# A change to a kernel

A Trainium2 kernel in Tile for eight cores. Each change is traced through the code before it is run; then its result is given, and at the end why.

## The inputs

From the reference program:

~~~python
D_MODEL = 1024
BATCH = 1
SEQ = 256
DEPTH = 2
N_EVEN = (DEPTH + 1) // 2
N_ODD = DEPTH // 2
A_QK_DIM = 64
A_V_DIM = 2 * A_QK_DIM
A_WIDTH = D_MODEL // 2
A_HEADS = A_WIDTH // A_V_DIM
ROPE_DIM = A_QK_DIM // 4
ROPE_THETA = 500000.0
Q_BLOCK = 128
B_WIDTH = D_MODEL // 2
B_HEADS = 8
B_HEAD_DIM = B_WIDTH // B_HEADS
CONV_WIDTH = 4
LRU_C = 8.0
IN_WIDTH = 3 * A_WIDTH + 2 * B_WIDTH
POOL_WINDOWS = (2, 4, 8, 16)
POOL_GROUPS = len(POOL_WINDOWS)
POOL_GROUP_DIM = D_MODEL // POOL_GROUPS
FFN_DIM = 2816
N_EXPERTS = 8
TOP_K = 2
EXPERT_DIM = 3584
NORM_EPS = 1e-6
SUBLN_EPS = 1e-5
kernel_name = "hybrid_diffattn_rglru_pool_moe"
~~~

The reference program's inputs, by name, type and shape, before any split over the cores:

~~~text
x: bfloat16 [1, 256, 1024]
ln_mix_even: bfloat16 [1, 1024]
w_in_even: bfloat16 [1, 1024, 2560]
lam_q1: bfloat16 [1, 64]
lam_k1: bfloat16 [1, 64]
lam_q2: bfloat16 [1, 64]
lam_k2: bfloat16 [1, 64]
subln_g: bfloat16 [1, 128]
conv_w: bfloat16 [1, 4, 512]
conv_b: bfloat16 [1, 512]
rg_wa: bfloat16 [1, 8, 64, 64]
rg_ba: bfloat16 [1, 8, 64]
rg_wx: bfloat16 [1, 8, 64, 64]
rg_bx: bfloat16 [1, 8, 64]
rg_lam: bfloat16 [1, 512]
w_out_even: bfloat16 [1, 1024, 1024]
ln_ffn_even: bfloat16 [1, 1024]
ffn_wg: bfloat16 [1, 1024, 2816]
ffn_wu: bfloat16 [1, 1024, 2816]
ffn_wd: bfloat16 [1, 2816, 1024]
ln_mix_odd: bfloat16 [1, 1024]
pool_w: bfloat16 [1, 4, 256, 256]
pool_scale: bfloat16 [1, 1024]
ln_ffn_odd: bfloat16 [1, 1024]
router_w: bfloat16 [1, 1024, 8]
moe_wg: bfloat16 [1, 8, 1024, 3584]
moe_wu: bfloat16 [1, 8, 1024, 3584]
moe_wd: bfloat16 [1, 8, 3584, 1024]
final_g: bfloat16 [1024]
~~~

## The kernel

This version passes the check below. Parts that the changes do not touch are left out, as marked.

~~~python
import ml_dtypes
import numpy as np
from concourse import bass, mybir
BF = mybir.dt.bfloat16
F16 = mybir.dt.float16
F32 = mybir.dt.float32
U32 = mybir.dt.uint32
ACTF = mybir.ActivationFunctionType
ALU = mybir.AluOpType
AXX = mybir.AxisListType.X
GROUPS = [list(range(8))]
ALLAX = ("core_a", "core_b", "hbm")
# ... lines 13 to 32 left out
def _tables():
    bf = lambda a: a.astype(ml_dtypes.bfloat16)
    h16 = lambda a: a.astype(np.float16).view(ml_dtypes.bfloat16)
    inv = 500000.0 ** (-np.arange(0, 16, 2, dtype=np.float32) / 16.0)
    ang = np.arange(256, dtype=np.float32)[:, None] * inv[None, :]
    cs = np.zeros((128, 2, 256), np.float32)
    cs[:, 0, :] = 1.0
    for m in (0, 64):
        cs[m : m + 8, 0, :] = np.cos(ang).T
        cs[m + 8 : m + 16, 0, :] = np.cos(ang).T
        cs[m : m + 8, 1, :] = np.sin(ang).T
        cs[m + 8 : m + 16, 1, :] = np.sin(ang).T
    ident = np.eye(128, dtype=np.float32)
    rot = np.zeros((128, 128), np.float32)
# ... lines 47 to 50 left out
    upper = np.triu(np.ones((128, 128), np.float32), 1)
    iota = np.tile(np.arange(256, dtype=np.float32), (128, 1))
    ta = np.concatenate([bf(ident), h16(ident)], axis=1)
    tb = np.concatenate([h16(rot), h16(cs.reshape(128, 512))], axis=1)
    tu = np.concatenate([bf(upper), bf(iota)], axis=1)
    q = np.arange(128)[:, None]
    k = np.arange(256)[None, :]
    dyn = []
    for b in range(2):
        dyn.append(h16(cs[:, :, b * 128 : (b + 1) * 128].reshape(128, 256) * 0.125))
        dyn.append(bf(np.where(k <= q + 128 * b, 0.0, -1e30).astype(np.float32)))
    dyn = np.concatenate(dyn, axis=1)
    cf = np.zeros((8, 4, 32), np.float32)
# ... lines 64 to 70 stand in the diff
    out = outs[0]
    pid = nc.partition_id()
    ta_np, tb_np, tu_np, dyn_np, cf_np = _tables()
    ta_d = nc.inline_tensor(ta_np, name="ta_t")
    tb_d = nc.inline_tensor(tb_np, name="tb_t")
    tu_d = nc.inline_tensor(tu_np, name="tu_t")
    dyn_d = nc.inline_tensor(dyn_np, name="dyn_t")
    cf_d = nc.inline_tensor(cf_np, name="cf_t")
    h128 = (pid // 2) * 128
    b128 = (pid % 2) * 128
    SYNC = mybir.DependencyInfo(mybir.DependencyClass.Sync, mybir.DependencyReason.DATA)
    NOSYNC = mybir.DependencyInfo(mybir.DependencyClass.NoSync, mybir.DependencyReason.DATA)
    bulk = []
    def bulk_dma(o, i):
        d = nc.sync.dma_start(out=o, in_=i)
        if len(bulk) >= DEPTH:
            tc.add_manual_dep(d.ins, bulk[-DEPTH].ins.name, SYNC, reason="bulk depth")
        bulk.append(d)
        return d
    const = tc.sbuf_pool(name="const", bufs=1)
    moe = tc.sbuf_pool(name="moe", bufs=1)
    ps = tc.psum_pool(name="ps", bufs=8)
    with const as cp, moe as mp, ps as pp:
        def bank(shape, dt=F32, name="b"):
            return pp.tile(shape, dt, name=name, tag="ps")
        def warm(src, n):
            w = bank([128] + list(src.shape[1:]), F32, "warm")
            for _ in range(n):
                nc.tensor.matmul(w[:], onesm[:], src, start=True, stop=True)
        ta = cp.tile([128, 256], BF, name="ta")
        ident = ta[:, 0:128]
        ident16 = ta[:, 128:256].bitcast(F16)
        tu = cp.tile([128, 384], BF, name="tu")
        upper = tu[:, 0:128]
        iota = tu[:, 128:384]
        vb = cp.tile([128, 32], F32, name="vb")
        onesm = cp.tile([128, 128], BF, name="onesm")
        ones1 = cp.tile([128, 128], BF, name="ones1")
# ... lines 109 to 115 stand in the diff
        hA = cp.tile([128, 2, 1024], F16, name="hA")
        wcat = [mp.tile([128, 8, 512], BF, name=f"mw{i}") for i in range(14)]
        wdc = []
        epst = cp.tile([128, 2], F32, name="epst")
        nc.vector.memset(epst[:, 0:1], EPS)
        nc.vector.memset(epst[:, 1:2], 1e-5)
        lnt = cp.tile([128, 8], F32, name="lnt")
        nc.scalar.preload_act_table_set("natural_log_exp_and_others")
        def rsqrt(o, i, tmp, e=0):
            n = i.shape[0]
            nc.scalar.activation(tmp, i, ACTF.Ln, bias=epst[0:n, e : e + 1])
            nc.scalar.activation(o, tmp, ACTF.Exp, scale=-0.5)
        G_LFE, G_LMO, G_LFO, G_FIN = 0, 8, 16, 24
        early = tc.sbuf_pool(name="early", bufs=1)
        with early as ep:
            x = ep.tile([128, 2, 1024], BF, name="x", tag="S4b")
            xv = ins["x"][0].rearrange("(a p) d -> p a d", p=128)
            rows0 = ep.tile([8, 128], BF, name="rows0")
            rowsA = ep.tile([7, 128], BF, name="rowsA")
            rowsC = ep.tile([3, 128], BF, name="rowsC")
            rowsB = ep.tile([32, 128], BF, name="rowsB")
            prow = ep.tile([1, 1024], BF, name="prow", tag="S5")
            nc.vector.memset(onesm[:], 1.0 / 1024.0)
            nc.vector.memset(rowsA[:], 0.0)
            nc.vector.memset(ones1[:], 1.0)
            win = ep.tile([128, 4, 8, 128], BF, name="win", tag="S8")
            wv_ = ins["w_in_even"][0].rearrange("(k p) f -> p k f", p=128)
# ... lines 143 to 145 left out
            nc.scalar.dma_start(out=rows0[:], in_=ins["ln_mix_even"][0].rearrange("(k p) -> k p", p=128))
            nc.sync.dma_start(out=win[:, 3, :, 0:64], in_=wv_[:, :, bass.ds(pid * 64 + 1536, 64)])
            nc.sync.dma_start(out=win[:, 3, :, 64:128], in_=wv_[:, :, bass.ds(pid * 64 + 2048, 64)])
            nc.sync.dma_start(out=win[:, 1], in_=wv_[:, :, bass.ds(h128 + 512, 128)])
            wax = ep.tile([64, 128], BF, name="wax")
            nc.sync.dma_start(out=wax[:, 0:64], in_=ins["rg_wa"][0, 0])
            nc.sync.dma_start(out=wax[:, 64:128], in_=ins["rg_wx"][0, 0])
            tb = ep.tile([128, 640], BF, name="tb", tag="U1")
            nc.sync.dma_start(out=tb[:], in_=tb_d[:, :])
            rot16 = tb[:, 0:128].bitcast(F16)
            kcs = tb[:, 128:640].bitcast(F16).rearrange("p (s t) -> p s t", s=2)
            dyn = ep.tile([128, 512], BF, name="dyn", tag="R9")
            nc.sync.dma_start(out=win[:, 0], in_=wv_[:, :, bass.ds(h128, 128)])
            nc.sync.dma_start(out=dyn[:], in_=dyn_d[:, bass.ds(b128 * 4, 512)])
            qcs = dyn[:, 0:256].bitcast(F16).rearrange("p (s t) -> p s t", s=2)
            mk = dyn[:, 256:512]
# ... lines 162 to 176 left out
            nc.gpsimd.dma_start(out=prow[:], in_=ins["pool_scale"][:, :])
            woa = ep.tile([128, 4, 128], BF, name="woa")
            wor = ep.tile([64, 8, 128], BF, name="wor", tag="t1", bufs=2)
            nc.sync.dma_start(out=woa[:], in_=ins["w_out_even"][0, 0:512, :].rearrange("(h p) f -> p h f", p=128))
            nc.sync.dma_start(out=wor[:], in_=ins["w_out_even"][0, 512:1024, :].rearrange("(h p) f -> p h f", p=64))
            wgu = ep.tile([128, 8, 704], BF, name="wgu", tag="S11")
            wgu16 = wgu[:].bitcast(F16)
            for hh in range(2):
                for s, nm in enumerate(("ffn_wg", "ffn_wu")):
                    bulk_dma(wgu[:, hh * 4 : hh * 4 + 4, s * 352 : (s + 1) * 352],
                             ins[nm][0, hh * 512 : hh * 512 + 512, :].rearrange("(k p) f -> p k f", p=128))
            bulk_dma(tu[:], tu_d[:, :])
            bulk_dma(pw[:], ins["pool_w"][0].rearrange("g (i p) f -> p g i f", p=128))
            wdn = ep.tile([128, 3, 1024], BF, name="wdn")
            bulk_dma(wdn[:, 0:2, :], ins["ffn_wd"][0, 0:256, :].rearrange("(k p) f -> p k f", p=128))
            bulk_dma(wdn[0:96, 2, :], ins["ffn_wd"][0, 256:352, :])
            rwb = ep.tile([128, 8, 8], BF, name="rwb")
            bulk_dma(rwb[:], ins["router_w"][0].rearrange("(k p) e -> p k e", p=128))
            bulk_dma(cf[:].rearrange("p a b -> p (a b)"), cf_d[:, bass.ds(pid * 128, 128)])
            mg = ins["moe_wg"][0, 0].rearrange("(k p) f -> p k f", p=128)
            mu = ins["moe_wu"][0, 0].rearrange("(k p) f -> p k f", p=128)
            md = ins["moe_wd"][0, 0].rearrange("(j p) f -> p j f", p=128)
# ... lines 199 to 204 left out
            junk = ep.tile([128, 2, 1024], BF, name="junk", tag="S4")
            nc.scalar.activation(junk[:, 0, :], x[:, 0, :], ACTF.Square, scale=1.0 / 32.0, accum_out=ssq[:, 0:1])
            nc.vector.scalar_tensor_tensor(junk[:, 1, :], x[:, 1, :], 1.0 / 1024.0, x[:, 1, :], ALU.mult, ALU.mult, accum_out=ssq[:, 1:2])
            rsqrt(rcol[:], ssq[:], lnt[:, 0:2])
            warm(onesm[:], 36)
            pv0 = bank([128, 8], BF, "pv0")
            nc.tensor.transpose(pv0[:], rows0[:], ident[0:8, 0:8])
            v0 = ep.tile([128, 8], F32, name="v0")
            nc.vector.tensor_copy(v0[:], pv0[:])
            rd = ep.tile([128, 2, 128], F16, name="rd")
            for a in range(2):
                nc.vector.tensor_scalar(rd[:, a, :], ident16, rcol[:, a : a + 1], None, ALU.mult)
            xT = ep.tile([128, 8, 256], F16, name="xT", tag="xT")
            for kk in range(4):
                pt = bank([128, 2, 256], F32, f"pt{kk}")
                for j in range(2):
                    for a in range(2):
                        k = 2 * kk + j
# ... lines 223 to 259 stand in the diff
            a2 = ep.tile([64, 256], F32, name="a2", tag="U6")
# ... lines 261 to 281 stand in the diff
            gg = ep.tile([64, 256], F32, name="gg", tag="R1")
# ... lines 283 to 368 stand in the diff
            nc.tensor.transpose(pvb[:], rowsB[:], ident[0:32, 0:32])
            vbi = nc.vector.tensor_copy(vb[:], pvb[:])
            tc.add_manual_dep(vbi.ins, oTi.ins.name, NOSYNC, reason="after attention")
            for k in range(8):
                if k % 2 == 0:
# ... lines 374 to 386 stand in the diff
            nc.scalar.activation(sqo[:], pm[:], ACTF.Square)
            psq = bank([1, 256], F32, "psq")
            nc.tensor.matmul(psq[:], onesm[:, 0:1], sqo[:], start=True, stop=True)
            sso = ep.tile([1, 256], F32, name="sso")
            ssi = nc.vector.tensor_copy(sso[:], psq[:])
            h1A = ep.tile([128, 8, 272], BF, name="h1A")
            ssA = ep.tile([8, 256], F32, name="ssA")
            nc.gpsimd.memset(h1A[:, :, 0:16], 0.0)
            h1v = h1A[:, :, 16:272]
# ... lines 396 to 407 stand in the diff
                                                   ppw[g // 2][:, (g % 2) * 256 : (g % 2) * 256 + 256], ALU.mult, ALU.mult)
                    tc.add_manual_dep(pwi.ins, ssi.ins.name, NOSYNC, reason="after exchange 2")
# ... lines 410 to 435 stand in the diff
            for dt_ in range(8):
                for f in range(2):
                    nc.tensor.matmul(pds[dt_ // 2][:, dt_ % 2, :], wdn[:, f, dt_ * 128 : (dt_ + 1) * 128], hid[:, f, :],
                                     start=f == 0 and dt_ % 2 == 0, stop=False)
            for i in range(4):
                for j in range(2):
                    dt_ = 2 * i + j
                    nc.tensor.matmul(pds[i][:, j, :], wdn[0:96, 2, dt_ * 128 : (dt_ + 1) * 128], hid[0:96, 2, :], start=False, stop=j == 1)
                pdv = pds[i][:].rearrange("p j (s t) -> p s j t", s=8)
# ... lines 445 to 465 stand in the diff
            r2 = ep.tile([128, 48], F32, name="r2")
# ... lines 467 to 473 stand in the diff
            nc.vector.tensor_tensor(s2[:, :, 1:48], xn[:, 2:8, 1:48], xn[:, 2:8, 0:47], ALU.add)
            nc.vector.tensor_tensor(s4[:, :, 3:48], s2[:, 2:6, 3:48], s2[:, 2:6, 1:46], ALU.add)
            nc.vector.tensor_tensor(s8[:, :, 7:48], s4[:, 2:4, 7:48], s4[:, 2:4, 3:44], ALU.add)
            nc.vector.tensor_tensor(ws[:, 0:2], xn[:, 0:2, 16:48], xn[:, 0:2, 15:47], ALU.add)
            nc.vector.tensor_tensor(ws[:, 2:4], s2[:, 0:2, 16:48], s2[:, 0:2, 14:46], ALU.add)
            nc.vector.tensor_tensor(ws[:, 4:6], s4[:, 0:2, 16:48], s4[:, 0:2, 12:44], ALU.add)
            nc.vector.tensor_tensor(ws[:, 6:8], s8[:, :, 16:48], s8[:, :, 8:40], ALU.add)
            wsv = ws[:].rearrange("p (g i) t -> p g i t", i=2)
            nc.vector.tensor_tensor(wsv, wsv, cf[:].unsqueeze(2).to_broadcast([128, 4, 2, 32]), ALU.mult)
            dd = ep.tile([128, 8, 32], F16, name="dd", tag="U8")
            nc.vector.tensor_tensor(dd[:], ws[:], xn[:, :, 16:48], ALU.subtract)
            py = bank([128, 8, 32], F32, "py")
            for g in range(4):
                for j in range(2):
                    for i in range(2):
                        nc.tensor.matmul(py[:, 2 * g + j, :], pw16[:, g, i, j * 128 : (j + 1) * 128], dd[:, 2 * g + i, :], start=i == 0, stop=i == 1)
            nc.vector.tensor_tensor(h3T[:], py[:], h2s[:, :, 16:48], ALU.add)
            sq3 = ep.tile([128, 8, 32], BF, name="sq3", tag="U9")
            nc.scalar.activation(sq3[:], h3T[:], ACTF.Square)
# ... lines 493 to 534 stand in the diff
        with late as lp:
            for q in range(4):
                t = lp.tile([128, 28, 256], BF, name=f"md{q}")
                for jj in range(7):
                    bulk_dma(t[:, jj * 4 : jj * 4 + 4, :], md[:, jj * 4 : jj * 4 + 4, q * 256 : (q + 1) * 256])
                wdc.append(t)
            mask = lp.tile([128, 2], BF, name="mask")
            nc.vector.tensor_scalar(mask[:], wcol[:, :, 0], 0.0, None, ALU.is_gt)
            ppos = bank([128, 2], F32, "ppos")
            nc.tensor.matmul(ppos[:], upper, mask[:], start=True, stop=False)
            nc.tensor.matmul(ppos[:, 1:2], ones1[:], mask[:, 0:1], start=False, stop=True)
            slot = lp.tile([128, 2], F32, name="slot")
            nc.vector.scalar_tensor_tensor(slot[:], ppos[:], 1.0, mask[:], ALU.add, ALU.mult)
            ecs = [lp.tile([128, 8, n, 32], BF, name=f"ec{n}") for n in (6, 2)]
            sel = lp.tile([128, 2, NS], BF, name="sel")
            selg = lp.tile([128, 2, NS], F16, name="selg")
            for a in range(2):
                nc.vector.tensor_scalar(sel[:, a, :], iota[:, 1 : 1 + NS], slot[:, a : a + 1], None, ALU.is_equal)
            xg = lp.tile([128, 8, NS], F16, name="xg")
            for i in range(2):
                px = bank([128, 4, NS], F32, f"px{i}")
# ... lines 556 to 561 left out
                else:
                    nc.scalar.copy(xg[:, 4:8, :], px[:])
            hid2 = lp.tile([128, 28, NS], BF, name="hid2")
            lsilu = None
            for i in range(14):
                pm2 = bank([128, 2, 2, NS], F32, f"pm2_{i}")
# ... lines 568 to 573 left out
                th2 = lp.tile([128, 2, NS], F32, name=f"th2_{i}", tag="th2", bufs=3)
                lsilu = nc.scalar.activation(th2[:], pm2[:, 0], ACTF.Silu)
                nc.vector.tensor_tensor(hid2[:, 2 * i : 2 * i + 2, :], th2[:], pm2[:, 1], ALU.mult)
                if i == 2:
                    for a in range(2):
                        nc.vector.tensor_scalar(selg[:, a, :], iota[:, 1 : 1 + NS], slot[:, a : a + 1], wcol[:, a, :], ALU.is_equal, ALU.mult)
                    pG = bank([NS, 2, 128], F16, "pG")
# ... lines 581 to 585 left out
            tc.add_manual_dep(ptab.ins, lsilu.ins.name, NOSYNC, reason="table after silu")
# ... lines 587 to 610 left out
            def place(q, y):
                pc = [bank([128, 256], F32, f"pc{q}{j}") for j in range(2)]
                o = ecs[q // 3]
                for j in range(2):
                    nc.tensor.matmul(pc[j][:], y[:, j, :], G[:], start=True, stop=True)
                    ev = (nc.vector.tensor_copy, nc.scalar.copy)[j]
                    ev(o[:, :, (q % 3) * 2 + j, :], pc[j][:].rearrange("p (s t) -> p s t", s=8))
            def sums(h, cc, inc):
                d0, n = (0, 6) if h == 0 else (6, 2)
                ds_ = slice(d0, d0 + n)
                cc.wait_inc(cc.sems[h], inc, acquire=[e5s[h][:]])
# ... lines 622 to 627 left out
            def norm(h, pr4, pt4):
# ... lines 629 to 632 left out
            with tc.collective(replica_groups=GROUPS, shared_outs=[e[:] for e in e5s], sems=2) as cc:
                incs = []
                def send(h):
                    incs.append(cc.remote_dma_broadcast_einops(e5s[h][:], ecs[h][:].rearrange("p s k t -> p s (k t)"), remote_sem=cc.sems[h],
# ... lines 637 to 660 left out
            tc.add_manual_dep(ln4.ins, ptab.ins.name, NOSYNC, reason="table first")
# ... lines 662 to 667 left out
            with tc.collective(replica_groups=GROUPS, shared_outs=[f[:] for f in fA], sems=2) as cc:
                incs = [cc.remote_dma_broadcast_einops(fA[h][:], fo[:, h * 512 : h * 512 + 512], remote_sem=cc.sems[h],
                                                       repeat="R (q a) d -> S (R q) a d", sizes={"a": 2}) for h in range(2)]
                for h in range(2):
                    cc.wait_inc(cc.sems[h], incs[h], acquire=[fA[h][:]])
# ... lines 673 to 675 left out
~~~

## The check

Each version is built for the chip and then run in the instruction-level simulator with its race detector on. The run must end, and the outputs must be finite and agree with the reference within bounds. A version can fail by a data race, a semaphore race, a deadlock, NaN or inf, wrong values, a read of memory that it has not written, or a refusal by the build. The simulator fills memory that was never written with NaN and refuses most reads of bytes that still belong to an earlier tile. Tile gives a tile its slot at its first write; tiles of one tag take their slots in the order in which the code first writes them, while other ready work may be reordered; a deadlock over slots is found when the kernel is built.

## Change 1, to the kernel above

~~~diff
--- before.py
+++ after.py
@@ -64,7 +64,7 @@
     for c in range(8):
         for g, w in enumerate((2, 4, 8, 16)):
             cf[c, g, :] = 1.0 / np.minimum(np.arange(32) + 32 * c + 1, w)
-    cf = np.tile(cf.reshape(1, 1024), (128, 1)).astype(np.float32)
+    cf = np.tile(cf.reshape(1, 1024), (128, 1)).astype(np.float16)
     return ta, tb, tu, dyn, cf
 def kernel(tc, ins, outs):
     nc = tc.nc
@@ -109,7 +109,7 @@
         pw = cp.tile([128, 4, 2, 256], BF, name="pw")
         pw16 = pw[:].bitcast(F16)
         rwf = cp.tile([128, 8, 8], F32, name="rwf")
-        cf = cp.tile([128, 4, 32], F32, name="cf")
+        cf = cp.tile([128, 4, 32], F16, name="cf")
         h3T = cp.tile([128, 8, 32], F32, name="h3T")
         gateh = cp.tile([32, 8, 1], F32, name="gateh")
         wcol = cp.tile([128, 2, 1], F32, name="wcol")
@@ -223,37 +223,119 @@
                         nc.tensor.matmul(pt[:, j, a * 128 : (a + 1) * 128], x[:, a, k * 128 : (k + 1) * 128], rd[:, a, :], start=True, stop=True)
                 nc.scalar.activation(xT[:, 2 * kk, :], pt[:, 0, :], ACTF.Copy, scale=v0[:, 2 * kk : 2 * kk + 1])
                 nc.vector.tensor_scalar(xT[:, 2 * kk + 1, :], pt[:, 1, :], v0[:, 2 * kk + 1 : 2 * kk + 2], None, ALU.mult)
-            pxg = bank([128, 256], F32, "pxg")
-            for k in range(8):
-                nc.tensor.matmul(pxg[:], win[:, 3, k, :], xT[:, k, :], start=k == 0, stop=k == 7)
-            pva = bank([128, 7], BF, "pva")
-            nc.tensor.transpose(pva[:], rowsA[:], ident[0:7, 0:7])
+            PE_ = {mybir.EngineType.PE}
+            xb = ep.tile([64, 259], F16, name="xb")
+            nc.gpsimd.memset(xb[:, 0:3], 0.0)
+            gbs = ep.tile([128, 256], F32, name="gbs")
+            gb = gbs[64:128, :]
+            wj = ep.tile([64, 4, 128], F16, name="wj")
+            cb16 = ep.tile([64, 1], F16, name="cb16")
+            hb = ep.tile([128, 1], F32, name="hb")
             va = ep.tile([128, 7], F32, name="va")
-            nc.vector.tensor_copy(va[:], pva[:])
+            vc = ep.tile([128, 3], F32, name="vc")
             C_CB, C_LAM, C_BG = 4, 5, 6
-            hb = ep.tile([128, 1], F32, name="hb")
-            nc.vector.tensor_scalar(hb[:], va[:, C_BG : C_BG + 1], -1.0, None, ALU.mult)
+            qs = ep.tile([128, 384], F16, name="qs", tag="U3")
+            qc = ep.tile([128, 384], F16, name="qc", tag="U4")
+            qkr = ep.tile([128, 384], F16, name="qkr")
+            v = ep.tile([128, 2, 128], F16, name="v")
+            lpr = ep.tile([128, 2], F32, name="lpr")
+            onesf = ep.tile([128, 128], F32, name="onesf")
+            nc.gpsimd.memset(lpr[:], 0.0)
+            nc.gpsimd.memset(onesf[:], 1.0)
+            lam4 = ep.tile([128, 4], F32, name="lam4")
+            sg8 = ep.tile([128, 1], F32, name="sg8")
+            mx = ep.tile([128, 12], F32, name="mx")
+            pr = ep.tile([128, 2, 256], F16, name="pr")
+            wt = ep.tile([128, 256], F16, name="wt")
+            wT = ep.tile([128, 2, 128], F16, name="wT")
+            on = ep.tile([128, 4], F32, name="on")
+            oj = ep.tile([128, 128], F32, name="oj", tag="wTj")
+            onb = ep.tile([128, 128], F16, name="onb")
+            oT = ep.tile([128, 128], F16, name="oT")
+            with tc.manual_schedule(engines=PE_):
+                pva = bank([128, 7], BF, "pva")
+                nc.tensor.transpose(pva[:], rowsA[:], ident[0:7, 0:7])
+                nc.vector.tensor_copy(va[:], pva[:])
+                for j in range(4):
+                    nc.vector.tensor_scalar(wj[:, j, :], wax[:], va[0:64, j : j + 1], None, ALU.mult)
+                nc.vector.tensor_copy(cb16[:], va[0:64, C_CB : C_CB + 1])
+                pxg = bank([128, 256], F32, "pxg")
+                for k in range(8):
+                    nc.tensor.matmul(pxg[:], win[:, 3, k, :], xT[:, k, :], start=k == 0, stop=k == 7)
+                nc.vector.tensor_copy(xb[:, 3:259], pxg[0:64, :])
+                nc.scalar.copy(gb, pxg[64:128, :])
+                pk = bank([128, 384], F32, "pk")
+                for k in range(8):
+                    nc.tensor.matmul(pk[:, 128:384], win[:, 1, k, :], xT[:, k, :], start=k == 0, stop=k == 7)
+                nc.vector.tensor_tensor(qs[:, 128:384], pk[:, 128:384], kcs[:, 1, :], ALU.mult)
+                nc.vector.tensor_tensor(qc[:, 128:384], pk[:, 128:384], kcs[:, 0, :], ALU.mult)
+                pg = bank([128, 260], F32, "pg")
+                for j in range(4):
+                    nc.tensor.matmul(pg[:, 0:256], wj[:, j, :], xb[:, j : j + 256], start=j == 0, stop=j == 3)
+                nc.tensor.matmul(pg[:, 256:257], wax[:], cb16[:], start=True, stop=True)
+                nc.vector.scalar_tensor_tensor(hb[:], pg[:, 256:257], -1.0, va[:, C_BG : C_BG + 1], ALU.mult, ALU.subtract)
+                pq = bank([128, 128], F32, "pq")
+                for k in range(8):
+                    nc.tensor.matmul(pq[:], win[:, 0, k, :], xT[:, k, bass.ds(b128, 128)], start=k == 0, stop=k == 7)
+                nc.vector.tensor_tensor(qs[:, 0:128], pq[:], qcs[:, 1, :], ALU.mult)
+                nc.vector.tensor_tensor(qc[:, 0:128], pq[:], qcs[:, 0, :], ALU.mult)
+                sc = [bank([128, 256], F32, f"sc{m}") for m in range(2)]
+                for m in range(2):
+                    nc.tensor.matmul(sc[m][:], ident, mk, start=True, stop=False)
+                prot = bank([128, 384], F32, "prot")
+                nc.tensor.matmul(prot[:], rot16, qs[:], start=True, stop=False)
+                nc.tensor.matmul(prot[:], ident16, qc[:], start=False, stop=True)
+                nc.scalar.copy(qkr[:], prot[:])
+                for m in range(2):
+                    nc.tensor.matmul(sc[m][:], qkr[m * 64 : m * 64 + 64, 0:128], qkr[m * 64 : m * 64 + 64, 128:384], start=False, stop=True)
+                    nc.vector.reduce_max(mx[:, m : m + 1], sc[m][:], axis=AXX, negate=True)
+                    nc.scalar.activation(pr[:, m, :], sc[m][:], ACTF.Exp, bias=mx[:, m : m + 1], accum_out=mx[:, 4 + m : 5 + m])
+                pvv = bank([128, 2, 128], F32, "pvv")
+                for a in range(2):
+                    for k in range(8):
+                        nc.tensor.matmul(pvv[:, a, :], xT[:, k, a * 128 : (a + 1) * 128], win[:, 2, k, :], start=k == 0, stop=k == 7)
+                nc.scalar.copy(v[:], pvv[:])
+                pvc = bank([128, 3], BF, "pvc")
+                nc.tensor.transpose(pvc[:], rowsC[:], ident[0:3, 0:3])
+                nc.vector.tensor_copy(vc[:], pvc[:])
+                nc.gpsimd.tensor_scalar(sg8[:], vc[:, 2:3], 0.8, None, ALU.mult)
+                for m in range(2):
+                    hs_ = slice(m * 64, m * 64 + 64)
+                    nc.vector.tensor_tensor(lpr[hs_, m : m + 1], vc[hs_, 0:1], vc[hs_, 1:2], ALU.mult)
+                plam = bank([128, 2], F32, "plam")
+                nc.tensor.matmul(plam[:], onesf[:], lpr[:], start=True, stop=True)
+                nc.scalar.activation(lam4[:, 0:2], plam[:], ACTF.Exp)
+                nc.vector.tensor_tensor(lam4[:, 2:3], lam4[:, 1:2], lam4[:, 0:1], ALU.subtract)
+                nc.vector.tensor_scalar(lam4[:, 3:4], lam4[:, 2:3], -0.2, None, ALU.add)
+                nc.vector.reciprocal(mx[:, 6:8], mx[:, 4:6])
+                nc.vector.scalar_tensor_tensor(mx[:, 8:9], mx[:, 4:5], mx[:, 7:8], lam4[:, 3:4], ALU.mult, ALU.mult)
+                nc.vector.scalar_tensor_tensor(wt[:], pr[:, 1, :], mx[:, 8:9], pr[:, 0, :], ALU.mult, ALU.add)
+                nc.gpsimd.tensor_scalar(mx[:, 9:10], mx[:, 6:7], float(1.0 / np.sqrt(128.0)), None, ALU.mult)
+                pwt = bank([128, 2, 128], F16, "pwt")
+                for a in range(2):
+                    nc.tensor.transpose(pwt[:, a, :], wt[:, a * 128 : (a + 1) * 128], ident16)
+                nc.vector.tensor_copy(wT[:], pwt[:])
+                po = bank([128, 128], F32, "po")
+                for a in range(2):
+                    nc.tensor.matmul(po[:], wT[:, a, :], v[:, a, :], start=a == 0, stop=a == 1)
+                nc.scalar.activation(oj[:], po[:], ACTF.Square, scale=mx[:, 9:10], accum_out=on[:, 0:1])
+                rsqrt(on[:, 1:2], on[:, 0:1], lnt[:, 2:3], 1)
+                nc.vector.tensor_scalar(onb[:], po[:], on[:, 1:2], mx[:, 6:7], ALU.mult, ALU.mult)
+                pot = bank([128, 128], F16, "pot")
+                nc.tensor.transpose(pot[:], onb[:], ident16)
+                oTi = nc.vector.tensor_scalar(oT[:], pot[:], sg8[:], None, ALU.mult)
             sp = ep.tile([64, 8], F32, name="sp")
             lamp = va[0:64, C_LAM : C_LAM + 1]
-            nc.vector.tensor_scalar(sp[:, 3:4], lamp, -1.0, None, ALU.mult)
-            nc.vector.tensor_tensor(sp[:, 0:1], sp[:, 3:4], lamp, ALU.max)
+            nc.gpsimd.tensor_scalar(sp[:, 3:4], lamp, -1.0, None, ALU.mult)
+            nc.gpsimd.tensor_tensor(sp[:, 0:1], sp[:, 3:4], lamp, ALU.max)
             nc.scalar.activation(sp[:, 1:2], sp[:, 0:1], ACTF.Exp, scale=-1.0)
             nc.scalar.activation(sp[:, 2:3], sp[:, 1:2], ACTF.Ln, bias=1.0)
-            nc.vector.scalar_tensor_tensor(sp[:, 4:5], sp[:, 3:4], 0.0, sp[:, 2:3], ALU.max, ALU.add)
-            nc.vector.tensor_scalar(sp[:, 5:6], sp[:, 4:5], -8.0, None, ALU.mult)
-            nc.vector.tensor_scalar(sp[:, 6:7], sp[:, 4:5], -16.0, None, ALU.mult)
-            xc = ep.tile([64, 256], F32, name="xc")
-            xc16 = ep.tile([64, 256], F16, name="xc16")
-            nc.vector.tensor_scalar(xc[:], pxg[0:64, :], va[0:64, 3:4], va[0:64, C_CB : C_CB + 1], ALU.mult, ALU.add)
-            for j in (2, 1):
-                s_ = 3 - j
-                nc.vector.scalar_tensor_tensor(xc[:, s_:256], pxg[0:64, 0 : 256 - s_], va[0:64, j : j + 1], xc[:, s_:256], ALU.mult, ALU.add)
-            nc.vector.tensor_copy(xc16[:, 0:3], xc[:, 0:3])
-            nc.vector.scalar_tensor_tensor(xc16[:, 3:256], pxg[0:64, 0:253], va[0:64, 0:1], xc[:, 3:256], ALU.mult, ALU.add)
-            pg = bank([128, 256], F32, "pg")
-            nc.tensor.matmul(pg[:], wax[:], xc16[:], start=True, stop=True)
+            nc.gpsimd.tensor_scalar(sp[:, 4:5], sp[:, 3:4], 0.0, None, ALU.max)
+            nc.gpsimd.tensor_tensor(sp[:, 4:5], sp[:, 4:5], sp[:, 2:3], ALU.add)
+            nc.gpsimd.tensor_scalar(sp[:, 5:6], sp[:, 4:5], -8.0, None, ALU.mult)
+            nc.gpsimd.tensor_scalar(sp[:, 6:7], sp[:, 4:5], -16.0, None, ALU.mult)
             eg = ep.tile([128, 256], F32, name="eg", tag="U2")
-            nc.scalar.activation(eg[:], pg[:], ACTF.Exp, scale=-1.0, bias=hb[:])
+            nc.scalar.activation(eg[:], pg[:, 0:256], ACTF.Exp, scale=-1.0, bias=hb[:])
             nc.scalar.activation(eg[:], eg[:], ACTF.Ln, bias=1.0)
             tr = ep.tile([64, 256], F32, name="tr", tag="U5")
             nc.scalar.activation(tr[:], eg[0:64, :], ACTF.Exp, scale=-1.0)
@@ -261,21 +343,23 @@
             nc.scalar.activation(a2[:], tr[:], ACTF.Exp, scale=sp[:, 6:7])
             ti = ep.tile([64, 256], F32, name="ti", tag="U7")
             nc.scalar.activation(ti[:], eg[64:128, :], ACTF.Exp, scale=-1.0)
-            nc.vector.tensor_scalar(a2[:], a2[:], 1.0 - 2.0**-24, None, ALU.min)
-            nc.scalar.activation(a2[:], a2[:], ACTF.Ln, bias=1.0, scale=-1.0)
+            nc.scalar.activation(a2[:], a2[:], ACTF.Ln, bias=1.0, scale=-(1.0 - 2.0**-24))
             nc.scalar.activation(a2[:], a2[:], ACTF.Exp, scale=0.5)
             av = ep.tile([64, 256], F32, name="av", tag="U8")
             nc.scalar.activation(av[:], tr[:], ACTF.Exp, scale=sp[:, 5:6])
-            nc.vector.tensor_tensor(ti[:], ti[:], xc16[:], ALU.mult)
+            xc = ep.tile([64, 256], F32, name="xc")
+            nc.vector.tensor_scalar(xc[:], xb[:, 3:259], va[0:64, 3:4], va[0:64, C_CB : C_CB + 1], ALU.mult, ALU.add)
+            for j in (2, 1, 0):
+                nc.vector.scalar_tensor_tensor(xc[:], xb[:, j : j + 256], va[0:64, j : j + 1], xc[:], ALU.mult, ALU.add)
+            nc.vector.tensor_tensor(ti[:], ti[:], xc[:], ALU.mult)
             nc.vector.tensor_tensor(ti[:], ti[:], a2[:], ALU.mult)
             hs = ep.tile([64, 256], F32, name="hs", tag="U9")
             nc.vector.tensor_tensor_scan(hs[:], av[:], ti[:], 0.0, ALU.mult, ALU.add)
-            gb = pxg[64:128, :]
             g2 = ep.tile([128, 256], F32, name="g2", tag="U10")
             gu_ = g2[64:128, :]
-            nc.scalar.activation(gu_, gb, ACTF.Square)
-            nc.vector.tensor_scalar(gu_, gu_, 0.044715, 1.0, ALU.mult, ALU.add)
-            nc.vector.tensor_tensor(gu_, gu_, gb, ALU.mult)
+            nc.gpsimd.tensor_tensor(gu_, gb, gb, ALU.mult)
+            nc.gpsimd.tensor_scalar(gu_, gu_, 0.044715, 1.0, ALU.mult, ALU.add)
+            nc.gpsimd.tensor_tensor(gu_, gu_, gb, ALU.mult)
             nc.scalar.activation(gu_, gu_, ACTF.Exp, scale=-1.5957691216057308)
             nc.scalar.activation(gu_, gu_, ACTF.Ln, bias=1.0)
             nc.scalar.activation(gu_, gu_, ACTF.Exp, scale=-1.0)
@@ -283,86 +367,11 @@
             nc.vector.tensor_tensor(gg[:], gu_, gb, ALU.mult)
             rec = ep.tile([64, 256], BF, name="rec")
             nc.vector.tensor_tensor(rec[:], hs[:], gg[:], ALU.mult)
-            pk = bank([128, 384], F32, "pk")
-            for k in range(8):
-                nc.tensor.matmul(pk[:, 128:384], win[:, 1, k, :], xT[:, k, :], start=k == 0, stop=k == 7)
-            pq = bank([128, 128], F32, "pq")
-            for k in range(8):
-                nc.tensor.matmul(pq[:], win[:, 0, k, :], xT[:, k, bass.ds(b128, 128)], start=k == 0, stop=k == 7)
-            qs = ep.tile([128, 384], F16, name="qs", tag="U3")
-            qc = ep.tile([128, 384], F16, name="qc", tag="U4")
-            nc.vector.tensor_tensor(qs[:, 128:384], pk[:, 128:384], kcs[:, 1, :], ALU.mult)
-            nc.vector.tensor_tensor(qc[:, 128:384], pk[:, 128:384], kcs[:, 0, :], ALU.mult)
-            nc.vector.tensor_tensor(qs[:, 0:128], pq[:], qcs[:, 1, :], ALU.mult)
-            nc.vector.tensor_tensor(qc[:, 0:128], pq[:], qcs[:, 0, :], ALU.mult)
-            prot = bank([128, 384], F32, "prot")
-            nc.tensor.matmul(prot[:], rot16, qs[:], start=True, stop=False)
-            nc.tensor.matmul(prot[:], ident16, qc[:], start=False, stop=True)
-            qkr = ep.tile([128, 384], F16, name="qkr")
-            nc.scalar.copy(qkr[:], prot[:])
-            sc = [bank([128, 256], F32, f"sc{m}") for m in range(2)]
-            for m in range(2):
-                nc.tensor.matmul(sc[m][:], ident, mk, start=True, stop=False)
-                nc.tensor.matmul(sc[m][:], qkr[m * 64 : m * 64 + 64, 0:128], qkr[m * 64 : m * 64 + 64, 128:384], start=False, stop=True)
-            pvv = bank([128, 2, 128], F32, "pvv")
-            for a in range(2):
-                for k in range(8):
-                    nc.tensor.matmul(pvv[:, a, :], xT[:, k, a * 128 : (a + 1) * 128], win[:, 2, k, :], start=k == 0, stop=k == 7)
-            v = ep.tile([128, 2, 128], F16, name="v")
-            nc.scalar.copy(v[:], pvv[:])
-            pvc = bank([128, 3], BF, "pvc")
-            nc.tensor.transpose(pvc[:], rowsC[:], ident[0:3, 0:3])
-            vc = ep.tile([128, 3], F32, name="vc")
-            nc.vector.tensor_copy(vc[:], pvc[:])
-            sg8 = ep.tile([128, 1], F32, name="sg8")
-            nc.vector.tensor_scalar(sg8[:], vc[:, 2:3], 0.8, None, ALU.mult)
-            lpr = ep.tile([128, 2], F32, name="lpr")
-            onesf = ep.tile([128, 128], F32, name="onesf")
-            nc.gpsimd.memset(lpr[:], 0.0)
-            nc.gpsimd.memset(onesf[:], 1.0)
-            for m in range(2):
-                hs_ = slice(m * 64, m * 64 + 64)
-                nc.vector.tensor_tensor(lpr[hs_, m : m + 1], vc[hs_, 0:1], vc[hs_, 1:2], ALU.mult)
-            plam = bank([128, 2], F32, "plam")
-            nc.tensor.matmul(plam[:], onesf[:], lpr[:], start=True, stop=True)
-            lam4 = ep.tile([128, 4], F32, name="lam4")
-            nc.scalar.activation(lam4[:, 0:2], plam[:], ACTF.Exp)
-            nc.vector.tensor_tensor(lam4[:, 2:3], lam4[:, 1:2], lam4[:, 0:1], ALU.subtract)
-            nc.vector.tensor_scalar(lam4[:, 3:4], lam4[:, 2:3], -0.2, None, ALU.add)
-            mx = ep.tile([128, 12], F32, name="mx")
-            pr = ep.tile([128, 2, 256], F16, name="pr")
-            for m in range(2):
-                nc.vector.reduce_max(mx[:, m : m + 1], sc[m][:], axis=AXX, negate=True)
-                nc.scalar.activation(pr[:, m, :], sc[m][:], ACTF.Exp, bias=mx[:, m : m + 1], accum_out=mx[:, 4 + m : 5 + m])
-            nc.vector.reciprocal(mx[:, 6:8], mx[:, 4:6])
-            nc.vector.scalar_tensor_tensor(mx[:, 8:9], mx[:, 4:5], mx[:, 7:8], lam4[:, 3:4], ALU.mult, ALU.mult)
-            wt = ep.tile([128, 256], F16, name="wt")
-            nc.vector.scalar_tensor_tensor(wt[:], pr[:, 1, :], mx[:, 8:9], pr[:, 0, :], ALU.mult, ALU.add)
-            pwt = bank([128, 2, 128], F16, "pwt")
-            for a in range(2):
-                nc.tensor.transpose(pwt[:, a, :], wt[:, a * 128 : (a + 1) * 128], ident16)
-            wT = ep.tile([128, 2, 128], F16, name="wT")
-            nc.vector.tensor_copy(wT[:], pwt[:])
-            po = bank([128, 128], F32, "po")
-            for a in range(2):
-                nc.tensor.matmul(po[:], wT[:, a, :], v[:, a, :], start=a == 0, stop=a == 1)
-            on = ep.tile([128, 4], F32, name="on")
-            oj = ep.tile([128, 128], F32, name="oj", tag="wTj")
-            nc.vector.tensor_scalar(mx[:, 9:10], mx[:, 6:7], float(1.0 / np.sqrt(128.0)), None, ALU.mult)
-            nc.scalar.activation(oj[:], po[:], ACTF.Square, scale=mx[:, 9:10], accum_out=on[:, 0:1])
-            rsqrt(on[:, 1:2], on[:, 0:1], lnt[:, 2:3], 1)
-            onb = ep.tile([128, 128], F16, name="onb")
-            nc.vector.tensor_scalar(onb[:], po[:], on[:, 1:2], mx[:, 6:7], ALU.mult, ALU.mult)
-            pot = bank([128, 128], F16, "pot")
-            nc.tensor.transpose(pot[:], onb[:], ident16)
-            oT = ep.tile([128, 128], F16, name="oT")
-            oTi = nc.vector.tensor_scalar(oT[:], pot[:], sg8[:], None, ALU.mult)
             recA = ep.tile([64, 8, 256], BF, name="recA")
             oA = ep.tile([128, 8, 128], F16, name="oA")
             with tc.collective(replica_groups=GROUPS, shared_outs=[recA[:], oA[:]], sems=2) as cc:
                 i1 = cc.remote_dma_broadcast_einops(recA[:], rec[:], remote_sem=cc.sems[0], repeat="R p f -> S p R f")
                 i2 = cc.remote_dma_broadcast_einops(oA[:], oT[:], remote_sem=cc.sems[1], repeat="R p f -> S p R f")
-                warm(oT[:], 24)
                 cc.wait_inc(cc.sems[0], i1, acquire=[recA[:]])
                 cc.wait_inc(cc.sems[1], i2, acquire=[oA[:]])
             pvb = bank([128, 32], BF, "pvb")
@@ -374,13 +383,17 @@
                     nc.vector.tensor_scalar(wgu16[:, k, :], wgu[:, k, :], vb[:, G_LFE + k : G_LFE + k + 1], None, ALU.mult)
                 else:
                     nc.scalar.activation(wgu16[:, k, :], wgu[:, k, :], ACTF.Copy, scale=vb[:, G_LFE + k : G_LFE + k + 1])
+            ppw = bank([128, 512], F32, "ppw0"), bank([128, 512], F32, "ppw1")
+            for j in range(2):
+                nc.tensor.matmul(ppw[j][:], ones1[0:1, :], prow[0:1, j * 512 : (j + 1) * 512], start=True, stop=True)
             pm = bank([128, 256], F32, "pm")
-            for a in range(2):
-                nc.tensor.matmul(pm[:, a * 128 : (a + 1) * 128], x[:, a, bass.ds(pid * 128, 128)], ident, start=a == 0, stop=False)
-            for r in range(8):
-                nc.tensor.matmul(pm[:], wor[:, r, :], recA[:, r, :], start=False, stop=False)
-            for h in range(4):
-                nc.tensor.matmul(pm[:], woa[:, h, :], oA[:, 2 * h : 2 * h + 2, :], start=False, stop=h == 3)
+            with tc.manual_schedule(engines=PE_):
+                for a in range(2):
+                    nc.tensor.matmul(pm[:, a * 128 : (a + 1) * 128], x[:, a, bass.ds(pid * 128, 128)], ident, start=a == 0, stop=False)
+                for r in range(8):
+                    nc.tensor.matmul(pm[:], wor[:, r, :], recA[:, r, :], start=False, stop=False)
+                for h in range(4):
+                    nc.tensor.matmul(pm[:], woa[:, h, :], oA[:, 2 * h : 2 * h + 2, :], start=False, stop=h == 3)
             h1o = ep.tile([128, 256], BF, name="h1o")
             nc.vector.tensor_copy(h1o[:], pm[:])
             sqo = ep.tile([128, 256], BF, name="sqo", tag="R9")
@@ -396,12 +409,9 @@
             with tc.collective(replica_groups=GROUPS, shared_outs=[h1v, ssA[:]], sems=2) as cc:
                 i1 = cc.remote_dma_broadcast_einops(h1v, h1o[:], remote_sem=cc.sems[0], repeat="R p f -> S p R f")
                 i2 = cc.remote_dma_broadcast_einops(ssA[:], sso[:], remote_sem=cc.sems[1], repeat="R p f -> S (R p) f")
-                warm(h1o[:], 16)
+                warm(h1o[:], 18)
                 cc.wait_inc(cc.sems[0], i1, acquire=[h1v])
                 cc.wait_inc(cc.sems[1], i2, acquire=[ssA[:]])
-            ppw = bank([128, 512], F32, "ppw0"), bank([128, 512], F32, "ppw1")
-            for j in range(2):
-                nc.tensor.matmul(ppw[j][:], ones1[0:1, :], prow[0:1, j * 512 : (j + 1) * 512], start=True, stop=True)
             for g in range(4):
                 for i in range(2):
                     pwi = nc.vector.scalar_tensor_tensor(pw16[:, g, i, :], pw[:, g, i, :], vb[:, G_LMO + 2 * g + i : G_LMO + 2 * g + i + 1],
@@ -410,26 +420,34 @@
             nc.vector.tensor_tensor(rwf[:], rwb[:], vb[:, G_LFO : G_LFO + 8].unsqueeze(2).to_broadcast([128, 8, 8]), ALU.mult)
             rb2 = ep.tile([128, 256], F32, name="rb2", tag="R1")
             hid = ep.tile([128, 3, 256], BF, name="hid")
+            pgus = []
+            with tc.manual_schedule(engines=PE_):
+                for f in range(3):
+                    m = 128 if f < 2 else 96
+                    pgu = bank([128, 2, 256], F32, f"pgu{f}")
+                    pgus.append(pgu)
+                    for s in range(2):
+                        for k in range(8):
+                            c0 = s * 352 + f * 128
+                            nc.tensor.matmul(pgu[0:m, s, :], wgu16[:, k, c0 : c0 + m], h1A[:, k, 16:272], start=k == 0, stop=k == 7)
+                    if f == 0:
+                        prb = bank([128, 256], F32, "prb")
+                        nc.tensor.matmul(prb[:], onesf[0:8, :], ssA[:], start=True, stop=True)
+            nc.scalar.activation(rb2[:], prb[:], ACTF.Ln, bias=epst[:, 0:1])
+            rbe = nc.scalar.activation(rb2[:], rb2[:], ACTF.Exp, scale=-0.5)
+            tsil = nc.scalar.preload_act_table_set("silu_and_others")
+            tc.add_manual_dep(tsil.ins, rbe.ins.name, NOSYNC, reason="table after norm")
             for f in range(3):
                 m = 128 if f < 2 else 96
-                pgu = bank([128, 2, 256], F32, f"pgu{f}")
+                t1 = ep.tile([128, 2, 256], F32, name=f"t1_{f}", tag="t1", bufs=2)
                 for s in range(2):
-                    for k in range(8):
-                        c0 = s * 352 + f * 128
-                        nc.tensor.matmul(pgu[0:m, s, :], wgu16[:, k, c0 : c0 + m], h1A[:, k, 16:272], start=k == 0, stop=k == 7)
-                if f == 0:
-                    prb = bank([128, 256], F32, "prb")
-                    nc.tensor.matmul(prb[:], onesf[0:8, :], ssA[:], start=True, stop=True)
-                    rsqrt(rb2[:], prb[:], rb2[:])
-                t1 = ep.tile([128, 2, 256], F32, name=f"t1_{f}", tag="t1", bufs=2)
-                nc.vector.tensor_tensor(t1[0:m], pgu[0:m], rb2[0:m, :].unsqueeze(1).to_broadcast([m, 2, 256]), ALU.mult)
+                    nc.vector.tensor_tensor(t1[0:m, s], pgus[f][0:m, s], rb2[0:m, :], ALU.mult)
                 th = ep.tile([128, 256], F32, name=f"th_{f}", tag="th", bufs=2)
-                nc.scalar.activation(th[0:m], t1[0:m, 0, :], ACTF.Exp, scale=-1.0)
-                nc.scalar.activation(th[0:m], th[0:m], ACTF.Ln, bias=1.0)
-                nc.scalar.activation(th[0:m], th[0:m], ACTF.Exp, scale=-1.0)
-                mm_ = ep.tile([128, 256], F32, name=f"mm_{f}", tag="mm", bufs=2)
-                nc.vector.tensor_tensor(mm_[0:m], t1[0:m, 0, :], t1[0:m, 1, :], ALU.mult)
-                nc.vector.tensor_tensor(hid[0:m, f, :], th[0:m], mm_[0:m], ALU.mult)
+                sil = nc.scalar.activation(th[0:m], t1[0:m, 0, :], ACTF.Silu)
+                tc.add_manual_dep(sil.ins, tsil.ins.name, NOSYNC, reason="table first")
+                nc.vector.tensor_tensor(hid[0:m, f, :], th[0:m], t1[0:m, 1, :], ALU.mult)
+            tln = nc.scalar.preload_act_table_set("natural_log_exp_and_others")
+            tc.add_manual_dep(tln.ins, sil.ins.name, NOSYNC, reason="table after silu")
             es = ep.tile([128, 8, 8, 48], BF, name="es", tag="S8")
             nc.gpsimd.memset(es[:, 0, :, 0:16], 0.0)
             pds = [bank([128, 2, 256], F32, f"pd{i}") for i in range(4)]
@@ -445,21 +463,23 @@
                 sl = slice(2 * i, 2 * i + 2)
                 ev = (nc.vector.tensor_copy, nc.scalar.copy)
                 ev[i % 2](es[:, :, sl, 16:48], pdv)
-                ev[1 - i % 2](es[:, 1:8, sl, 0:16], pdv[:, 0:7, :, 16:32])
+                evi = ev[1 - i % 2](es[:, 1:8, sl, 0:16], pdv[:, 0:7, :, 16:32])
             e3 = ep.tile([128, 8, 384], BF, name="e3", tag="S11")
             with tc.collective(replica_groups=GROUPS, shared_outs=[e3[:]], sems=1) as cc:
                 i1 = cc.remote_dma_broadcast_einops(e3[:], es[:].rearrange("p s k t -> p s (k t)"), remote_sem=cc.sems[0],
                                                     rearrange="R p S f -> S p R f")
-                warm(es[:, 7, 6:8, 16:48], 32)
+                warm(es[:, 0:4, 6:8, 16:48], 14)
                 cc.wait_inc(cc.sems[0], i1, acquire=[e3[:]])
-            ph2 = bank([128, 8, 48], F32, "ph2")
-            nc.tensor.matmul(ph2[:], ident, h1A[:, :, bass.ds(pid * 32, 48)], start=True, stop=False)
-            for r in range(8):
-                nc.tensor.matmul(ph2[:], ident, e3[:, r, :], start=False, stop=r == 7)
             sq2 = ep.tile([128, 8, 48], BF, name="sq2", tag="U4")
-            nc.scalar.activation(sq2[:], ph2[:], ACTF.Square)
             h2s = ep.tile([128, 8, 48], F32, name="h2s", tag="U1")
-            nc.vector.tensor_copy(h2s[:], ph2[:])
+            for hh in range(2):
+                ks = slice(hh * 4, hh * 4 + 4)
+                ph2 = bank([128, 4, 48], F32, f"ph2_{hh}")
+                nc.tensor.matmul(ph2[:], ident, h1A[:, ks, bass.ds(pid * 32, 48)], start=True, stop=False)
+                for r in range(8):
+                    nc.tensor.matmul(ph2[:], ident, e3[:, r, hh * 192 : hh * 192 + 192], start=False, stop=r == 7)
+                nc.scalar.activation(sq2[:, ks], ph2[:], ACTF.Square)
+                nc.vector.tensor_copy(h2s[:, ks], ph2[:])
             pr2 = bank([128, 48], F32, "pr2")
             for k in range(8):
                 nc.tensor.matmul(pr2[:], onesm[:], sq2[:, k, :], start=k == 0, stop=k == 7)
@@ -467,7 +487,7 @@
             rsqrt(r2[:], pr2[:], r2[:])
             xn = ep.tile([128, 8, 48], F16, name="xn", tag="U3")
             nc.vector.tensor_tensor(xn[:], h2s[:], r2[:].unsqueeze(1).to_broadcast([128, 8, 48]), ALU.mult)
-            ws = ep.tile([128, 8, 32], F32, name="ws", tag="U2")
+            ws = ep.tile([128, 8, 32], F16, name="ws", tag="U2")
             s2 = ep.tile([128, 6, 48], F16, name="s2", tag="U5")
             s4 = ep.tile([128, 4, 48], F16, name="s4", tag="U6")
             s8 = ep.tile([128, 2, 48], F16, name="s8", tag="U7")
@@ -493,42 +513,43 @@
             h3g = ep.tile([128, 8, 32], BF, name="h3g", tag="U10")
             nc.vector.tensor_tensor(h3g[:], h3T[:], vb[:, G_LFO : G_LFO + 8].unsqueeze(2).to_broadcast([128, 8, 32]), ALU.mult)
             pl = bank([32, 8], F32, "pl")
-            for k in range(8):
-                nc.tensor.matmul(pl[:], h3T[:, k, :], rwf[:, k, :], start=k == 0, stop=k == 7)
             pr3 = bank([32, 1], F32, "pr3")
-            for k in range(8):
-                nc.tensor.matmul(pr3[:], sq3[:, k, :], onesm[:, 0:1], start=k == 0, stop=k == 7)
-            r3 = ep.tile([32, 1], F32, name="r3")
-            rsqrt(r3[:], pr3[:], lnt[0:32, 3:4])
             pt3 = bank([32, 8, 128], BF, "pt3")
-            for k in range(8):
-                nc.tensor.transpose(pt3[:, k, :], h3g[:, k, :], ident)
-            h3n = ep.tile([32, 1024], F16, name="h3n", tag="S4")
-            pt3f = pt3[:].rearrange("p k f -> p (k f)")
-            lg = ep.tile([32, 8], F32, name="lg")
-            nc.vector.tensor_scalar(lg[:], pl[:], r3[:], None, ALU.mult)
-            nc.vector.tensor_scalar(h3n[:, 0:512], pt3f[:, 0:512], r3[:], None, ALU.mult)
-            nc.scalar.activation(h3n[:, 512:1024], pt3f[:, 512:1024], ACTF.Copy, scale=r3[:])
+            with tc.manual_schedule(engines=PE_):
+                for k in range(8):
+                    nc.tensor.matmul(pl[:], h3T[:, k, :], rwf[:, k, :], start=k == 0, stop=k == 7)
+                for k in range(8):
+                    nc.tensor.matmul(pr3[:], sq3[:, k, :], onesm[:, 0:1], start=k == 0, stop=k == 7)
+                for k in range(8):
+                    nc.tensor.transpose(pt3[:, k, :], h3g[:, k, :], ident)
             t8 = ep.tile([32, 8], F32, name="t8")
             i8 = ep.tile([32, 8], U32, name="i8")
             i8f = ep.tile([32, 8], F32, name="i8f")
+            gt = ep.tile([32, 4], F32, name="gt")
+            oh = ep.tile([32, 2, 8], F32, name="oh")
+            lg = ep.tile([32, 8], F32, name="lg")
+            r3 = ep.tile([32, 1], F32, name="r3")
+            nc.vector.tensor_copy(lg[:], pl[:])
             nc.vector.max(t8[:], lg[:])
-            gt = ep.tile([32, 4], F32, name="gt")
+            nc.vector.max_index(i8[:], t8[:], lg[:])
+            nc.vector.tensor_copy(i8f[:, 0:2], i8[:, 0:2])
             nc.vector.tensor_tensor(gt[:, 0:1], t8[:, 1:2], t8[:, 0:1], ALU.subtract)
-            nc.scalar.activation(gt[:, 1:2], gt[:, 0:1], ACTF.Exp)
-            nc.vector.max_index(i8[:], t8[:], lg[:])
-            nc.vector.tensor_copy(i8f[:], i8[:])
+            for j in range(2):
+                nc.vector.tensor_scalar(oh[:, j, :], iota[0:32, 0:8], i8f[:, j : j + 1], None, ALU.is_equal)
+            rsqrt(r3[:], pr3[:], lnt[0:32, 3:4])
+            nc.scalar.activation(gt[:, 1:2], gt[:, 0:1], ACTF.Exp, scale=r3[:])
             nc.vector.tensor_scalar(gt[:, 2:3], gt[:, 1:2], 1.0, None, ALU.add)
-            nc.vector.reciprocal(gt[:, 2:3], gt[:, 2:3])
-            nc.vector.tensor_tensor(gt[:, 3:4], gt[:, 2:3], gt[:, 1:2], ALU.mult)
-            ga = ep.tile([32, 8], F32, name="ga")
-            gbb = ep.tile([32, 8], F32, name="gbb")
-            nc.vector.tensor_scalar(ga[:], iota[0:32, 0:8], i8f[:, 0:1], gt[:, 2:3], ALU.is_equal, ALU.mult)
-            nc.vector.tensor_scalar(gbb[:], iota[0:32, 0:8], i8f[:, 1:2], gt[:, 3:4], ALU.is_equal, ALU.mult)
-            nc.vector.tensor_tensor(gateh[:, :, 0], ga[:], gbb[:], ALU.add)
+            nc.vector.reciprocal(gt[:, 3:4], gt[:, 2:3])
+            nc.vector.scalar_tensor_tensor(lg[:], oh[:, 1, :], gt[:, 1:2], oh[:, 0, :], ALU.mult, ALU.add)
+            gi = nc.vector.tensor_scalar(gateh[:, :, 0], lg[:], gt[:, 3:4], None, ALU.mult)
+            h3n = ep.tile([32, 1024], F16, name="h3n", tag="S4")
+            pt3f = pt3[:].rearrange("p k f -> p (k f)")
+            nc.vector.tensor_scalar(h3n[:, 0:512], pt3f[:, 0:512], r3[:], None, ALU.mult)
+            nc.scalar.activation(h3n[:, 512:1024], pt3f[:, 512:1024], ACTF.Copy, scale=r3[:])
             with tc.collective(replica_groups=GROUPS, shared_outs=[hA[:], wcol[:]], sems=2) as cc:
+                i2 = cc.remote_dma_broadcast_einops(wcol[:], gateh[:], remote_sem=cc.sems[1], rearrange="R (q a) S v -> S (R q) a v", sizes={"a": 2})
                 i1 = cc.remote_dma_broadcast_einops(hA[:], h3n[:], remote_sem=cc.sems[0], repeat="R (q a) d -> S (R q) a d", sizes={"a": 2})
-                i2 = cc.remote_dma_broadcast_einops(wcol[:], gateh[:], remote_sem=cc.sems[1], rearrange="R (q a) S v -> S (R q) a v", sizes={"a": 2})
+                warm(h3g[:], 14)
                 cc.wait_inc(cc.sems[0], i1, acquire=[hA[:]])
                 cc.wait_inc(cc.sems[1], i2, acquire=[wcol[:]])
         late = tc.sbuf_pool(name="late", bufs=1, reuse_waits="tile")
~~~

### Trace

1. Hunks in order.
   - `cf` table and tile go from F32 to F16.
   - The attention and RG-LRU fronts are merged into a `manual_schedule` block for the tensor engine, with new tiles `xb`, `gbs`, `wj`, `cb16`. `pg` grows to 260 columns, and some vector work moves to GpSimd.
   - `a2` loses its `min`, and `xc` is computed from `xb`.
   - The old attention block and `warm(oT[:], 24)` go.
   - `ppw` moves up before `pm`, and the `pm` matmuls are put in a manual block.
   - The FFN gets three `pgu` banks at once, Silu, and two table preloads.
   - `warm` in exchange 3 gets a bigger source. `ph2` is split in halves. `ws` becomes F16.
   - The router picks on raw logits, the two sends before the MoE swap, and a `warm(h3g[:], 14)` is added.

2. `cf`: the host table is [128, 1024] float16, and `cf_d[:, bass.ds(pid * 128, 128)]` fills 4×32 columns of an F16 tile, so the DMA needs no cast on the sync queue. The product is `wsv` (F16) times `cf` (F16). Values run from 1/16 to 1, and F16 rounds them by about 2^-11. `dd` was already F16, so the added error is of the size already taken.

3. Convolution by weights. `xb[:, 0:3]` is zeroed, and `nc.vector.tensor_copy(xb[:, 3:259], pxg[0:64, :])` puts input t at column t+3. Tap j reads `xb[:, j : j + 256]`, which is input t-3+j. The old code shifted tap j by 3-j, which agrees for j=0, 1, 2 and 3. `wj[:, j, :]` scales row c of `wax` by `va[c, j]`, and c is the contraction row, so the sum over j is the old product less the conv bias.
   The bias goes through `nc.tensor.matmul(pg[:, 256:257], wax[:], cb16[:], start=True, stop=True)`. `hb` becomes -pg - bg, which is what `Exp(scale=-1, bias=hb)` needs.

4. Does that `start=True` harm `pg[:, 0:256]`? The bank is 260×4 = 1040 bytes, so it is one bank. The Trainium skill's PSUM page states that a first matmul clears the bits of the whole bank, not the data. The four-tap group ended at `stop=j == 3` and no later matmul adds to columns 0..255, so the values stand. `eg` reads them after `hb`, which reads column 256.

5. Tensor-engine order. In the block, each producer of a matmul's operand depends only on earlier matmuls.
   - `va` comes from `pva`, and `wj` and `cb16` from `va`.
   - `xb` comes from `pxg`; `qs` and `qc` come from `pk` and `pq`.
   - `qkr` comes from `prot`, which precedes the closing `sc` matmuls.
   - `lpr` comes from `pvc`, `lam4` from `plam`, and `wt` from both.
   - `po` follows `pwt` and `pvv`; `pot` follows `po`.
   No backward edge appears.

6. Banks, with eight slots. First writes go pva, pxg, pk, pg, pq, sc0, sc1, prot, then pvv, pvc, plam, pwt, po, pot. Taking the strictest rotation, pvv takes pva's slot, pvc takes pxg's, plam takes pk's and pwt takes pg's. Is the last a cycle? `pg` is let go by `nc.scalar.activation(eg[:], pg[:, 0:256], ...)`, which stands after the block in the code. It needs only `pg` and `hb`, and the scalar engine is not in `PE_`, so it can run first. `po` after pq and `pot` after sc0 are released by attention steps already fed. Not a cycle.

7. `pxg` has two readers: the vector copy of partitions 0–63 and `nc.scalar.copy(gb, pxg[64:128, :])`. They are in different quadrants and both are ordered after the matmuls by tile tracking. `gb` is now SBUF, so the GpSimd operations on `gu_` and `gb` touch no PSUM. The other GpSimd operands (`sp`, `va`, `vc`, `sg8`, `mx`) are SBUF too. `gbs[0:64]` and `g2[0:64]` are unwritten and never read. In `gg`, both vector inputs start at partition 64, the same quadrant.

8. Without `min`, can `Ln` see zero? `scale=-(1.0 - 2.0**-24)` is exact in fp32. With a2=1 the argument is 2^-24, which is positive. Its source is the exponential of a non-positive number, because `sp[:, 6:7]` is -16 times a softplus. So a NaN needs an exponential above one, which nothing here suggests.

9. Attention tiles: `onesf` and `lpr` are memset before the block, and `onesf[0:8, :]` is still alive for `prb`. `mx` columns 4, 5, 6, 7, 8 and 9 are each written before they are read; 10 and 11 are not read. Removing `warm(oT...)` removes no wait, since the collective still has both `wait_inc` lines.

10. `ppw` earlier: `prow` is loaded before, and `ones1` is memset. The two banks stay until `pw16`, which follows `ssi`. Live then are ppw0, ppw1, pgu0, prb, pgu1 and pgu2, six in all. The four `pd` banks need two releases. `pw16` needs `vb`, `pw` and `ppw` and nothing from `pd`, and `prb` is freed by the `Ln`. So it progresses.

11. FFN: `rb2` is Ln with the eps bias, then Exp at -0.5, the same as `rsqrt`. `t1[0:m, s]` has one PSUM input and one SBUF input. Silu(t1₀)·t1₁ equals the old product. For f=2, m=96 in `t1`, `th`, `hid` and the `wdn[0:96, 2, ...]` matmul. Tag `t1` with two slots runs wor, t1_0, t1_1, t1_2; `wor` was last read in `pm`, and t1_2 takes t1_0's slot after `hid` f=0.
    Tables: `tsil` is held after `rbe`, each `sil` after `tsil`, and `tln` after the last `sil`. The next Ln is `r2`, which waits on exchange 3. Whether sil 0 could follow `tln` is not pinned, but t1_2 cannot be written before sil 0 has read slot t1_0; sil 1 is ready before sil 2. The skill's ScalarE page says the back end places a load before each activation that needs one.

12. Exchange 3: the `warm` source has shape [128,4,2,32] and is written by the i=3 copy into `es`; the bank that `warm` writes takes 256 F32 or 1024 bytes. The access has a partition dim and three free dims, within four. `ph2_hh` is 4×48=192 F32. `e3` is laid out (k t), so columns hh*192..hh*192+191 are k=4hh..4hh+3, matching `ks`. Both halves of `sq2` and `h2s` are filled before use.

13. Router: `r3` is positive, so max and index on raw logits choose the same experts. `Exp` of the raw difference with `scale=r3[:]` gives e. The gates are oh0/(1+e) and e·oh1/(1+e). `lg` is reused after `max_index`, a tracked hazard. `i8f[:, 0:2]` is all that is read.

14. Sends swapped: `i2` still pairs with `sems[1]` and `i1` with `sems[0]`, and each wait names its own. `h3g` is written before the new `warm`. Space: gbs 1024, wj 1024, xb 518 and oh 64 are added; xc16 512, two mm 2048, ga and gbb 64 and half of cf 256 go, so the total does not grow materially.

15. Forecast: no fault follows from the printed lines. The riskiest new access is the column-256 matmul with `start=True` in the bank that `eg` reads; it is closed by the completed group and by `hb` standing between. Remaining doubt lies in F16 rounding near a router tie and in how the builder treats the manual blocks. The version is expected to pass.

Verdict before the run: it passes the check (chance of passing: 80 in 100).

### Result

The version was refused by the build.

~~~text
AssertionError: tensor_tensor on nc.gpsimd: max with in0 dt.float32, in1 dt.float32 and out dt.float32 has no Pool-engine datapath: with a floating-point out the Pool engine runs only pow, or add, subtract and mult on floating-point inputs (neuron-cc: NCC_IBIR766 "the Pool engine only supports pow/add/subtract/mult for float TensorTensor", or NCC_IXCG966 / NCC_IXCG083 when in0 is a 32- or 64-bit integer); use nc.vector.tensor_tensor
~~~

## Trying a fix

The message refuses a `tensor_tensor` on `nc.gpsimd` with op max and inputs and output float32: with a floating-point output the Pool engine runs only pow, add, subtract and mult there. The one printed line that fits is `nc.gpsimd.tensor_tensor(sp[:, 0:1], sp[:, 3:4], lamp, ALU.max)`, since `sp` and `va` are F32 tiles. The change moved it from the Vector engine. Step 7 looked only at whether GpSimd operands lie in PSUM, not at the operation. A repair can take this maximum on the engine that the message itself names: `nc.vector`. The other Pool `tensor_tensor` lines use add or mult. The Pool `tensor_scalar` on `sp[:, 4:5]` also takes a max; the message does not judge that form, but it is moved too, so that no float max stays on Pool.

~~~diff
--- before.py
+++ after.py
@@ -328,8 +328,8 @@
             lamp = va[0:64, C_LAM : C_LAM + 1]
             nc.gpsimd.tensor_scalar(sp[:, 3:4], lamp, -1.0, None, ALU.mult)
-            nc.gpsimd.tensor_tensor(sp[:, 0:1], sp[:, 3:4], lamp, ALU.max)
+            nc.vector.tensor_tensor(sp[:, 0:1], sp[:, 3:4], lamp, ALU.max)
             nc.scalar.activation(sp[:, 1:2], sp[:, 0:1], ACTF.Exp, scale=-1.0)
             nc.scalar.activation(sp[:, 2:3], sp[:, 1:2], ACTF.Ln, bias=1.0)
-            nc.gpsimd.tensor_scalar(sp[:, 4:5], sp[:, 3:4], 0.0, None, ALU.max)
+            nc.vector.tensor_scalar(sp[:, 4:5], sp[:, 3:4], 0.0, None, ALU.max)
             nc.gpsimd.tensor_tensor(sp[:, 4:5], sp[:, 4:5], sp[:, 2:3], ALU.add)
             nc.gpsimd.tensor_scalar(sp[:, 5:6], sp[:, 4:5], -8.0, None, ALU.mult)
~~~

Both maxima go to the Vector engine, where the earlier version took the first one, with the same operands, all starting at partition 0. Tile tracks the crossings between engines, and no tile or byte is added. The remaining Pool arithmetic is add and mult on SBUF. The refusal came early in the build, so a later fault, in the bank order under the manual blocks or in a table preload, could still show. Chance of passing: 82 in 100.

The patched version passed the check.

The run confirms that with both maxima on the Vector engine the build goes through and the check passes; the patched version was not run on a chip. The patch cures the fault and gives up only two Pool placements among those the change made. Both edits were tested together, so whether the `tensor_scalar` with `ALU.max` on `sp[:, 4:5]` needed to move is not proven. The printed code shows no other place to mend.

## Why change 1 failed

The rule that decides the case comes from the build's message: a `tensor_tensor` with a floating-point output has on the Pool engine only a short list of operations, and the maximum is not on it. Before the change `nc.vector` took both maxima, the second inside a fused `scalar_tensor_tensor`, so the rule never applied to them.

On a chip. The build refuses this version, so no program exists and nothing reaches a chip.

On a chip. The build refuses this version, so no program exists and nothing reaches a chip.

The trace in hindsight. Step 7 is true in what it states but stopped short. It cleared the GpSimd operands because "`sp`, `va`, `vc`, `sg8`, `mx`" are SBUF, which tests memory and never the operation or dtype. The line `nc.gpsimd.tensor_tensor(sp[:, 0:1], sp[:, 3:4], lamp, ALU.max)` was quoted in no step. The diff gave a hint: this is an old vector line with only its engine changed, and `max` was the one new `tensor_tensor` operation on that engine besides add and mult. The limit on operations itself shows only in the message.

Step 14's list omits `cb16`, two bytes a partition, but its conclusion holds: with `cb16` the listed sizes add 2,632 bytes against 2,880 that go, and `ws` frees nothing because it shares tag U2 with the 1,024-byte `eg`. Step 11 was wrong that the order of sil 0 and `tln` is not pinned: each Silu is the first write of a `th` tile, tiles of one tag are first written in code order, and `tln` is held after the last Silu; the patched version keeps those lines. Step 15 was false in saying that no fault follows from the printed lines, and it named as the riskiest an access that the patched version keeps.

To carry over. When elementwise lines move from the vector engine to GpSimd, check each one's operation and dtypes against what that engine runs, not only that its operands lie in SBUF; there a `tensor_tensor` with a floating-point output may only be pow, or add, subtract or mult on floating-point inputs, and `max` is refused.
